# A change to a kernel

A Trainium2 kernel in raw Bass for eight cores. Each change is traced through the code before it is run; then its result is given, and at the end why.

## The inputs

From the reference program:

~~~python
D_MODEL = 1024
BATCH = 16
SEQ = 2048
DEPTH = 1
SB_HEADS = 8
SB_HEAD_DIM = 64
MLA_HEADS = 8
MLA_NOPE_DIM = 64
MLA_ROPE_DIM = 32
MLA_V_DIM = 64
Q_LORA_RANK = 384
KV_LORA_RANK = 256
D_FF = 2816
CONV_WIDTH = 3
BLOCK_Q = 128
ROPE_BASE = 10000.0
EPS = 1e-6
SB_WIDTH = SB_HEADS * SB_HEAD_DIM
MLA_WIDTH = MLA_HEADS * MLA_V_DIM
MIX_WIDTH = SB_WIDTH + MLA_WIDTH
IN_COLS = 3 * SB_WIDTH + Q_LORA_RANK + KV_LORA_RANK + MLA_ROPE_DIM
MLA_QK_DIM = MLA_NOPE_DIM + MLA_ROPE_DIM
def setup_inputs(seed: int = 0) -> dict:
    key = jax.random.key(seed)
    ks = jax.random.split(key, 20)
    f32 = jnp.float32
    def nrm(k, shape, fan_in):
        return jax.random.normal(k, shape, f32) * (fan_in ** -0.5)
    def gain(k, shape):
        return 1.0 + 0.02 * jax.random.normal(k, shape, f32)
    x = jax.random.normal(ks[0], (BATCH, SEQ, D_MODEL), f32)
    offset = jax.random.randint(ks[1], (BATCH, 1), 0, 1024, dtype=jnp.int32)
    positions = (jnp.arange(SEQ, dtype=jnp.int32)[None, :] + offset).astype(jnp.int32)
    return {
        "x": x,
        "positions": positions,
        "g_mix": gain(ks[2], (DEPTH, D_MODEL)),
        "w_in": nrm(ks[3], (DEPTH, D_MODEL, IN_COLS), D_MODEL),
        "g_cq": gain(ks[4], (DEPTH, Q_LORA_RANK)),
        "w_uq": nrm(ks[5], (DEPTH, Q_LORA_RANK, MLA_HEADS * MLA_QK_DIM), Q_LORA_RANK),
        "g_ckv": gain(ks[6], (DEPTH, KV_LORA_RANK)),
        "w_ukv": nrm(ks[7], (DEPTH, KV_LORA_RANK, MLA_HEADS * (MLA_NOPE_DIM + MLA_V_DIM)), KV_LORA_RANK),
        "g_sb_out": gain(ks[8], (DEPTH, SB_WIDTH)),
        "g_mla_out": gain(ks[9], (DEPTH, MLA_WIDTH)),
        "w_out": nrm(ks[10], (DEPTH, MIX_WIDTH, D_MODEL), MIX_WIDTH),
        "g_ffn": gain(ks[11], (DEPTH, D_MODEL)),
        "w_up": nrm(ks[12], (DEPTH, D_MODEL, 2 * D_FF), D_MODEL),
        "conv_w": nrm(ks[13], (DEPTH, CONV_WIDTH, 2 * D_FF), CONV_WIDTH),
        "conv_b": 0.01 * jax.random.normal(ks[14], (DEPTH, 2 * D_FF), f32),
        "w_down": nrm(ks[15], (DEPTH, D_FF, D_MODEL), D_FF),
        "g_final": gain(ks[16], (D_MODEL,)),
    }
~~~

## The kernel

This version passes the check below. Parts that the changes do not touch are left out, as marked.

~~~python
import contextlib
import math
import numpy as np
import ml_dtypes
import concourse.bass as bass
import concourse.mybir as mybir
from concourse.bass_utils import run_bass_kernel_spmd
F32 = mybir.dt.float32
BF16 = mybir.dt.bfloat16
I32 = mybir.dt.int32
U8 = mybir.dt.uint8
AF = mybir.ActivationFunctionType
ALU = mybir.AluOpType
D = 1024
NCORES = 8
EPS = 1e-6
DFF = 2816
NJ = DFF // 128
# ... lines 19 to 26 left out
class Arena:
    def __init__(self, ap, limit):
        self.ap, self.off, self.limit = ap, 0, limit
    def take(self, shape, dt):
        esz = {F32: 4, BF16: 2, I32: 4}[dt]
        free = 1
# ... lines 33 to 47 left out
        self.at = {}
    def use(self, key, bank, takers=1):
        self.filled[bank] += 1
        before = self.taken[bank]
        self.taken[bank] += takers
        self.at[key] = (bank, before, self.filled[bank], self.taken[bank])
class Tally:
    def __init__(self):
        self.n, self.at = 0, {}
    def add(self, key):
        self.n += 1
        self.at[key] = self.n
def build_program(S, NSEQ):
    NB = S // 128
    NT = S // 512
    NU = NSEQ * NT
# ... lines 64 to 66 left out
        return nc.dram_tensor(name, list(shape), dt, kind="ExternalInput").ap()
# ... lines 68 to 100 left out
    SBP = [sb_pieces(T) for T in range(NT)]
# ... lines 102 to 106 left out
    def y_mp(u):
        st = [] if 0 <= u < NU else [("none", -1, 0)] * 25
# ... lines 109 to 116 left out
    def y_up(u):
        st = [("hc", u, 0)] if u % NT else []
        for j in range(NJ + 1):
            if j < NJ:
                st.append(("ug", u, j))
            if j:
                st.append(("cv", u, j - 1))
            if j < NJ:
                st += [("uv", u, j), ("cg", u, j)]
            if j:
                st.append(("gt", u, j - 1))
        return st
    def y_dense(u):
        n, p, d = u + 1, u - 1, u - 2
# ... lines 131 to 149 stand in the diff
        def placed(items, cost):
            total = sum(cost) or 1
# ... lines 152 to 157 left out
        py = placed(ys, [COST.get(it[0], 1) for it in ys])
# ... lines 159 to 166 left out
    def x_ml(u):
        p = MLP[u % NT]
# ... lines 169 to 173 left out
    ORDER = y_dense(-1)
    for u in range(NU):
# ... lines 176 to 183 stand in the diff
    slab_no, slab_end, slab_src = {}, [], []
    sb_no, sb_list = {}, []
# ... lines 186 to 188 left out
    def ybank(key, takers=1):
        nonlocal ny
        bk.use(key, 5 + ny % 3, takers)
        ny += 1
    def slab(item, group, row, end):
        slab_no.setdefault(item, []).append(len(slab_end))
        slab_end.append(end)
        slab_src.append((group, row))
# ... lines 197 to 202 stand in the diff
            if s0 is not None:
                pair, hh, kb, ql = ps[s0]
# ... lines 205 to 207 left out
                if hh == 0 and kb == 4 * T + 3:
                    lkz_c.add((u, pair, 0))
                    lkz_c.add((u, pair, 1))
                    kv_no[(u, "s", pair)] = len(kv_end)
# ... lines 212 to 214 left out
        elif kind == "sb":
            ps = SBP[T]
            _, s1, s2, s3, s4 = lags(i, len(ps), 5)
# ... lines 218 to 242 left out
        elif kind in TRN:
            if kind == "norm":
                xseq.add((u, i))
# ... lines 246 to 249 left out
            xn_c.add((kind, u, i))
        elif kind in ("tr", "ctr", "otr", "htr"):
            ybank((u, kind, i))
        elif kind == "c":
# ... lines 254 to 261 stand in the diff
            ybank((u, "qk", i), 2 if i < 4 else 1)
        elif kind == "v":
# ... lines 264 to 266 left out
            ybank((u, "v", i))
# ... lines 268 to 282 left out
        elif kind in ("ug", "uv"):
# ... lines 284 to 286 left out
        elif kind in ("cg", "cv"):
# ... lines 288 to 297 left out
    at = bk.at
# ... lines 299 to 305 left out
    with contextlib.ExitStack() as es:
        def sbt(name, shape, dt):
            return es.enter_context(nc.sbuf_tensor(name, list(shape), dt))
        def sem(name):
            return es.enter_context(nc.semaphore(name))
# ... lines 311 to 315 left out
        stat = arena.take([128, 96], F32)
        so = [arena.take([128, 8], F32) for _ in range(4)]
        sc = [arena.take([128, 8], F32) for _ in range(2)]
        cos_t = [arena.take([128, NB, 16], F32) for _ in range(NSEQ)]
        sin_t = [arena.take([128, NB, 16], F32) for _ in range(NSEQ)]
        kr_tm = arena.take([128, 4, 32], F32)
# ... lines 322 to 336 left out
        o_sb = [arena.take([128, 4, 512], BF16) for _ in range(2)]
        o_ml = arena.take([128, 4, 512], BF16)
# ... lines 339 to 350 left out
        xt = [xt_flat[:, i * D:(i + 1) * D] for i in range(2)]
        oT = xt_flat.bitcast(BF16).rearrange("p (a b) -> p a b", a=8)
        x1 = arena.take([128, 4, D], F32)
# ... lines 354 to 367 left out
        junk = th[1].bitcast(BF16)
# ... lines 369 to 379 left out
        full = [sem("full%d" % i) for i in range(8)]
        free = [sem("free%d" % i) for i in range(8)]
        k_cbf, k_invf, k_cw, k_gmix, k_gcb, k_gob, k_gffn, k_gfin = (
            sem(n) for n in ("k_cbf", "k_invf", "k_cw", "k_gmix", "k_gcb", "k_gob", "k_gffn", "k_gfin"))
        k_qz, k_vone = sem("k_qz"), sem("k_vone")
        l_c = [sem("l_c%d" % i) for i in range(WSLOTS)]
        st_w = [sem("st_w%d" % i) for i in range(WSLOTS)]
        l_pos = sem("l_pos")
        l_w = [sem("l_w%d" % i) for i in range(WSLOTS)]
        l_k = [sem("l_k%d" % i) for i in range(2)]
        l_v = [sem("l_v%d" % i) for i in range(2)]
        l_xt = [sem("l_xt%d" % i) for i in range(2)]
        l_x1 = [sem("l_x1_%d" % i) for i in range(4)]
# ... lines 393 to 404 stand in the diff
        n_av = 0
        for u, what, p in a_list:
            T = u % NT
            if what == "s":
                pair, hh, kb, ql = SBP[T][p]
                end = (u, "o", pair) if kb == 0 and hh == 1 else None
            else:
                h, kb, ql = MLP[T][p]
                end = (u, "mo", h) if kb == 0 else None
# ... lines 414 to 418 left out
        def is_full(eng, key):
            i, _, n, _ = at[key]
            eng.wait_ge(full[i], n)
            return banks[i]
        def is_taken(eng, key):
            i, _, _, n = at[key]
            eng.wait_ge(free[i], n)
        def freed(key):
            return free[at[key][0]]
        def wait_sp(eng, u, p):
            eng.wait_ge(d_sp, sp_c.at[(u, p)])
# ... lines 430 to 456 left out
        def wait_conv(eng, u, j, half):
            b, T = divmod(u, NT)
            if T:
                eng.wait_ge((d_cg, d_cv)[half], (b * (NT - 1) + T - 1) * NJ + j + 1)
            else:
                is_taken(eng, (u, ("ug", "uv")[half], j))
        class Own:
            def __init__(self, eng, sem_):
                self.eng, self.sem, self.n = eng, sem_, 0
            def settle(self, ins):
                ins.then_inc(self.sem)
                self.n += 1
                self.eng.wait_ge(self.sem, self.n)
        def tensor_program(pe):
            pe.wait_ge(k_cbf, 16)
            def fill(key):
                i, n, _, _ = at[key]
                if n:
                    pe.wait_ge(free[i], n)
# ... lines 476 to 481 left out
            for it in ORDER:
# ... lines 483 to 485 left out
                if kind == "sa":
                    ps = SBP[T]
                    s0 = lags(i, len(ps), 1)[0]
                    if s0 is not None:
                        pair, hh, kb, ql = ps[s0]
# ... lines 491 to 502 left out
                elif kind == "sb":
                    ps = SBP[T]
                    _, _, s2, _, s4 = lags(i, len(ps), 5)
                    if s2 is not None:
                        pair, hh, kb, ql = ps[s2]
# ... lines 508 to 513 left out
                        if two:
                            pe.wait_ge(d_lks, lks_c.at[(u, s2 - 2)])
                            ins = pe.matmul(p[:, 0:n], lhsT=nones, rhs=LKS[(pair % 2) * 2 + hh][:, ql:512], start=False, stop=True, skip_group_check=True)
                        ins.then_inc(full[at[(u, "c", s2)][0]])
                    if s4 is not None:
                        pair, hh, kb, ql = ps[s4]
# ... lines 520 to 568 left out
                elif kind in ("tr", "otr", "htr"):
                    key = (u, kind, i)
                    src = {"tr": "norm", "otr": "on", "htr": "hn"}[kind]
                    ptr = fill(key)[:].bitcast(BF16)
                    pe.wait_ge(d_xn, xn_c.at[(src, u, i)])
# ... lines 574 to 577 left out
                elif kind == "c":
# ... lines 579 to 581 left out
                    pa, pb_ = fill((u, "ca", i)), fill((u, "cb", i))
# ... lines 583 to 586 left out
                    ins.then_inc(full[at[(u, "ca", i)][0]])
                    for kc in range(8):
                        ins = pe.matmul(pb_[:, 0:256], lhsT=hT[:, kc, i * 128:(i + 1) * 128], rhs=w1[:, kc, 80:336], start=(kc == 0), stop=(kc == 7))
                    ins.then_inc(full[at[(u, "cb", i)][0]])
# ... lines 591 to 628 left out
                elif kind == "mC":
# ... lines 630 to 633 left out
                    pe.wait_ge(d_kcp, kcp_c.at[(u, i)])
# ... lines 635 to 661 left out
                elif kind == "dn":
# ... lines 663 to 665 left out
                    if i == 0:
                        pe.wait_ge(d_gt, gt_c.at[(u, NJ - 1)])
                    p = fill((u, "dn", i))
                    for j in range(NJ):
                        ins = pe.matmul(p[:, 0:256], lhsT=gT[:, j, blk * 128:(blk + 1) * 128], rhs=wd[j // 11][:, j % 11, :], start=(j == 0), stop=(j == NJ - 1))
                    ins.then_inc(full[at[(u, "dn", i)][0]])
        def scalar_program(act):
            own = Own(act, s_act)
            def evac(key, dst, src, scale=None):
                is_full(act, key)
                if scale is None:
                    ins = act.activation(out=dst, in_=src, func=AF.Copy)
                else:
                    ins = act.activation(out=dst, in_=src, func=AF.Copy, scale=scale)
                ins.then_inc(freed(key))
# ... lines 681 to 689 stand in the diff
                b, T = divmod(u, NT)
                if kind == "sa":
                    ps = SBP[T]
                    s1 = lags(i, len(ps), 2)[1]
                    if s1 is not None:
# ... lines 695 to 699 left out
                        act.activation(out=e_sb[g % 2][:, 0:n], in_=p[:, 0:n], func=AF.Exp).then_inc(freed((u, "z", s1)))
                elif kind == "sb":
                    ps = SBP[T]
                    _, s1, _, s3, _ = lags(i, len(ps), 5)
                    if s3 is not None:
# ... lines 705 to 708 left out
                        act.activation(out=a_sb[k % 4][:, 0:n], in_=p[:, 0:n], func=AF.Exp).then_inc(freed((u, "c", s3)))
                    if s1 is not None:
# ... lines 711 to 713 left out
                        if g >= 3:
                            u3, p3 = sb_list[g - 3]
                            is_full(act, (u3, "c", p3))
                            if (u3, p3) in lks_c.at:
                                act.wait_ge(d_lks, lks_c.at[(u3, p3)])
                        act.activation(out=sp_sb[g % 3][:, 0:n], in_=e_sb[g % 2][:, 0:n], func=AF.Ln, bias=1.0).then_inc(d_sp)
                elif kind == "ma":
                    ps = MLP[T]
                    s1 = lags(i, len(ps), 2)[1]
                    if s1 is not None:
# ... lines 724 to 727 left out
                        act.activation(out=a_sb[k % 4][:, 0:n], in_=p[:, 0:n], func=AF.Exp, scale=MLA_SCALE).then_inc(freed((u, "mz", s1)))
                elif kind == "tab":
                    for bb in range(NSEQ):
# ... lines 731 to 760 stand in the diff
                    p = banks[at[key][0]]
# ... lines 762 to 771 stand in the diff
                    blk, g = divmod(i, 2)
                    m = u * 8 + i
# ... lines 774 to 777 left out
                    act.activation(out=qr, in_=qv[:, :, 64:96], func=AF.Copy).then_inc(d_qr)
                    if i >= 2:
                        is_full(act, (u, "mtr", i - 2))
# ... lines 781 to 787 stand in the diff
                    act.wait_ge(st_v, 16 * (u + 1))
                    act.wait_ge(st_k, 16 * (u + 1))
# ... lines 790 to 796 stand in the diff
                        for pair in range(4):
                            is_taken(act, (u, "o", pair))
                        for h in range(8):
# ... lines 800 to 816 stand in the diff
                    key = (u, "ug" if half == 0 else "uv", i)
                    cj = i * 2 + half
                    dst = (cg if half == 0 else cv)[i % 2]
                    p = is_full(act, key)
                    if u * NJ + i >= 2:
                        act.wait_ge(d_gt, u * NJ + i - 1)
                    act.activation(out=dst, in_=p[:], func=AF.Identity, scale=cw[:, cj, 2:3], bias=cw[:, cj, 3:4]).then_inc(d_lin)
                    if T < NT - 1:
                        if i == 0 and half == 0 and T:
                            act.wait_ge(d_hc, b * (NT - 1) + T)
                        act.activation(out=halo[:, cj, :], in_=p[:, 510:512], func=AF.Copy).then_inc(d_hal)
                elif kind == "gt":
                    wait_conv(act, u, i, 0)
# ... lines 830 to 843 stand in the diff
                is_full(dve, key)
                if scale is None:
                    ins = dve.tensor_copy(dst, src)
                else:
                    ins = dve.tensor_scalar(out=dst, in0=src, scalar1=scale, scalar2=None, op0=ALU.mult)
                ins.then_inc(freed(key))
            def evac_tr(key, dst, parts):
                p = banks[at[key][0]][:].bitcast(BF16)[:, 0:parts * 128]
# ... lines 852 to 857 stand in the diff
                return xn[xn_slot[k]]
            dve.wait_ge(k_gmix, 16)
            for it in ORDER:
                kind, u, i = it[0], it[1], it[2]
                b, T = divmod(u, NT)
                if kind == "sa":
                    ps = SBP[T]
                    s3 = lags(i, len(ps), 4)[3]
                    if s3 is not None:
                        pair, hh, kb, ql = ps[s3]
                        if kb > 0:
# ... lines 869 to 872 left out
                            if kb == 4 * T + 3:
                                dve.wait_ge(d_lkz, lkz_c.at[(u, pair, hh)])
                            else:
                                dve.wait_ge(d_lks, lks_c.at[(u, s3 - 2)])
                            mul(lk[:, ql:512], lk[:, ql:512], sp_sb[g % 3][:, 0:512 - ql], ALU.add).then_inc(d_lks)
                elif kind == "sb":
                    ps = SBP[T]
                    s4 = lags(i, len(ps), 5)[4]
                    if s4 is not None and ps[s4][1] == 1 and ps[s4][2] == 0:
                        pair = ps[s4][0]
                        if u >= 2 and pair == 0:
                            dve.wait_ge(d_xn, xn_c.at[("on", u - 2, 3)])
                        evac((u, "o", pair), o_sb[u % 2][:, :, pair * 128:(pair + 1) * 128], banks[4][:].rearrange("p (a b) -> p a b", a=4))
                elif kind == "mb":
                    ps = MLP[T]
                    s2 = lags(i, len(ps), 3)[2]
                    if s2 is not None and ps[s2][1] == 0:
# ... lines 890 to 892 left out
                        if u >= 1 and h == 0:
                            dve.wait_ge(d_xn, xn_c.at[("on", u - 1, 3)])
                        rs = rec[h % 4]
                        own.settle(dve.reciprocal(rs, ov[:, :, 64]))
                        mul(o_ml[:, :, h * 64:(h + 1) * 64], ov[:, :, 0:64], rs.unsqueeze(2).to_broadcast([128, 4, 64])).then_inc(freed(key))
                elif kind == "tab":
                    dve.wait_ge(k_invf, 16)
                    for bb in range(NSEQ):
                        dve.wait_ge(l_pos, 16 * (bb + 1))
                        own.settle(dve.tensor_copy(posf, posi))
                        own.settle(mul(ang, invf.unsqueeze(1).to_broadcast([128, NB, 16]), posf.unsqueeze(2).to_broadcast([128, NB, 16])))
                        for which, shift in ((0, 0.0), (1, 0.25)):
                            own.settle(dve.tensor_scalar(out=rt0, in0=ang, scalar1=1.0 / TWO_PI, scalar2=shift, op0=ALU.mult, op1=ALU.add))
                            own.settle(dve.tensor_copy(ki, rt0))
                            own.settle(dve.tensor_copy(rt0, ki))
                            if bb or which:
                                dve.wait_ge(d_trig, 2 * bb + which)
                            own.settle(dve.scalar_tensor_tensor(out=rt1, in0=rt0, scalar=-CW1, in1=ang, op0=ALU.mult, op1=ALU.add))
                            own.settle(dve.scalar_tensor_tensor(out=rt1, in0=rt0, scalar=-CW2, in1=rt1, op0=ALU.mult, op1=ALU.add))
# ... lines 912 to 931 stand in the diff
                        key = (u, nm, i)
                        p = is_full(dve, key)
# ... lines 934 to 945 stand in the diff
                    x1v, x2v = kr_tm[:, :, 0:16], kr_tm[:, :, 16:32]
                    mul(rq[0], x1v, cs)
                    own.settle(mul(rq[1], x2v, sn))
                    mul(kro[:, :, 0:16], rq[0], rq[1], ALU.subtract)
                    mul(rq[2], x2v, cs)
                    own.settle(mul(rq[3], x1v, sn))
                    mul(kro[:, :, 16:32], rq[2], rq[3], ALU.add).then_inc(d_kro)
                elif kind == "qk":
                    key = (u, "qk", i)
                    p = banks[at[key][0]]
# ... lines 956 to 966 stand in the diff
                    blk, g = divmod(i, 2)
                    m = u * 8 + i
# ... lines 969 to 978 left out
                    own.settle(mul(rq[3], qr[:, :, 0:16], sinb))
                    mul(qtm[s][:, :, 80:96], rq[2], rq[3], ALU.add).then_inc(d_qtm)
# ... lines 981 to 983 left out
                        if u:
                            dve.wait_ge(st_vm, 16 * u)
# ... lines 986 to 992 stand in the diff
                    dve.wait_ge(st_v, 16 * (u + 1))
                    dve.wait_ge(st_k, 16 * (u + 1))
# ... lines 995 to 1011 stand in the diff
                    key = (u, "op", i)
                    if half == 0:
                        dve.wait_ge(l_x1[blk], 16 * (u + 1))
# ... lines 1015 to 1029 stand in the diff
                    own.settle(mul(hc[:, :, 0], halo[:, :, 1], cw[:, :, 1]))
                    own.settle(mul(hc[:, :, 1], halo[:, :, 0], cw[:, :, 0]))
                    own.settle(mul(hc[:, :, 0], hc[:, :, 0], hc[:, :, 1], ALU.add))
                    mul(hc[:, :, 1], halo[:, :, 1], cw[:, :, 0]).then_inc(d_hc)
                    dve.wait_ge(d_hc, b * (NT - 1) + T)
                elif kind in ("cg", "cv"):
# ... lines 1036 to 1038 left out
                    dst = (cg if half == 0 else cv)[i % 2]
# ... lines 1040 to 1042 left out
                    dve.wait_ge(d_lin, lin_c.at[(u, i, half)])
                    if T < NT - 1:
                        dve.wait_ge(d_hal, hal_c.at[(u, i, half)])
                    own.settle(dve.scalar_tensor_tensor(out=dst[:, 1:512], in0=p[:, 0:511], scalar=w1, in1=dst[:, 1:512], op0=ALU.mult, op1=ALU.add))
                    ins = dve.scalar_tensor_tensor(out=dst[:, 2:512], in0=p[:, 0:510], scalar=w0, in1=dst[:, 2:512], op0=ALU.mult, op1=ALU.add)
                    ins.then_inc(freed(key))
                    if T:
                        is_taken(dve, key)
                        mul(dst[:, 0:2], dst[:, 0:2], hc[:, cj, :], ALU.add).then_inc(done)
                elif kind == "gt":
                    dve.wait_ge(d_th, u * NJ + i + 1)
                    s = i % 2
                    dve.scalar_tensor_tensor(out=cg[s], in0=th[s], scalar=1.0, in1=cg[s], op0=ALU.add, op1=ALU.mult).then_inc(d_sg)
                elif kind == "dn":
                    q, blk = divmod(i, 4)
                    key = (u, "dn", i)
                    p = is_full(dve, key)
                    xs = x1[:, blk, q * 256:(q + 1) * 256]
                    dve.scalar_tensor_tensor(out=xs, in0=p[:, 0:256], scalar=0.5, in1=xs, op0=ALU.mult, op1=ALU.add).then_inc(freed(key))
                elif kind == "en":
                    n = u * 4 + i
# ... lines 1064 to 1070 stand in the diff
            nw = 0
            def weights():
                nonlocal nw
# ... lines 1074 to 1083 left out
            for it in ORDER:
                kind, u, i = it[0], it[1], it[2]
                b, T = divmod(u, NT)
                if kind == "sa":
                    ps = SBP[T]
                    s0 = lags(i, len(ps), 1)[0]
                    if s0 is not None and ps[s0][1] == 0 and ps[s0][2] == 4 * T + 3:
                        pair = ps[s0][0]
                        gp = u * 4 + pair
                        if gp >= 2:
                            u2, pair2 = divmod(gp - 2, 4)
                            n2 = len(SBP[u2 % NT]) // 4
                            is_full(pool, (u2, "c", (pair2 + 1) * n2 - 2))
                            is_full(pool, (u2, "c", (pair2 + 1) * n2 - 1))
# ... lines 1098 to 1103 stand in the diff
                        pool.wait_ge(d_kro, u + 1)
                    if i >= 2:
                        is_full(pool, (u, "mtr", i - 2))
                    pool.tensor_copy(ktm[i % 2][:, :, 64:96], kro[:, blk, :].unsqueeze(1).to_broadcast([128, 4, 32])).then_inc(d_kcp)
                elif kind == "gt":
                    n = u * NJ + i
                    pool.wait_ge(d_sg, n + 1)
                    wait_conv(pool, u, i, 1)
                    pool.tensor_tensor(out=gT[:, i, :], in0=cg[i % 2], in1=cv[i % 2], op=ALU.mult).then_inc(d_gt)
                done.update(ends_of(it))
                weights()
        def sync_program(sp):
# ... lines 1116 to 1160 left out
            for it in ORDER:
# ... lines 1162 to 1164 left out
                if kind == "xload":
                    n = u * 4 + i
                    tb = T * 4 + i
                    if n >= 2:
                        sp.wait_ge(d_xn, xn_c.at[("norm", (n - 2) // 4, (n - 2) % 4)])
                    if i < 2 and u >= 3:
                        is_full(sp, (u - 3, "op", 7))
                    sp.dma_start(out=xt[n % 2], in_=x_d[b, tb * 128:(tb + 1) * 128, :]).then_inc(l_xt[n % 2], 16)
# ... lines 1173 to 1215 left out
                elif kind == "xl":
# ... lines 1217 to 1219 left out
                    sp.dma_start(out=x1[:, i, :], in_=x_d[b, tb * 128:(tb + 1) * 128, :]).then_inc(l_x1[i], 16)
                elif kind == "en":
                    tb = T * 4 + i
                    sp.wait_ge(d_y, u * 4 + i + 1)
                    sp.dma_start(out=out_d[b, tb * 128:(tb + 1) * 128, :], in_=x1[:, i, :]).then_inc(st_y[i], 16)
                done.update(ends_of(it))
                weights()
            for i in range(4):
                sp.wait_ge(st_y[i], 16 * NU)
# ... lines 1229 to 1286 left out
def kernel(**inputs):
    x = np.asarray(inputs["x"], np.float32)
    pos = np.asarray(inputs["positions"], np.int32)
    B, S, _ = x.shape
# ... lines 1291 to 1308 left out
~~~

## The check

Each version is built for the chip and then run in the instruction-level simulator with its race detector on. The run must end, and the outputs must be finite and agree with the reference within bounds. A version can fail by a data race, a semaphore race, a deadlock, NaN or inf, wrong values, a read of memory that it has not written, or a refusal by the build. The simulator fills memory that was never written with NaN and refuses most reads of bytes that still belong to an earlier tile. The race detector takes semaphore waits and drains, with what follows from them, as order. Queue order serves between TensorE's matmuls and transposes, except in the row-tile case below; on another engine it does not order a compute instruction's write after an earlier compute instruction's read, whatever the distance. It also counts as data races, when nothing orders them, two engines on one PSUM bank and 32-partition quadrant, reads included; two matmuls from different row tiles of one tiling mode into one bank and quadrant; and two Pool instructions in which different Q7 cores both read or both write the same 16 partitions, the cores being counted from each operand's start partition. A wait on an engine's compute instruction covers its earlier compute instructions. Most reads of SBUF or PSUM bytes last written under another tensor's name are refused, padding included.

## Change 1, to the kernel above

~~~diff
--- before.py
+++ after.py
@@ -131,19 +131,19 @@
         mp = y_mp(u)
         st = [("xload", n, 0), ("xload", n, 1)] + mp[:3] + [("dn", d, 0)] + mp[3:9] + [("dn", d, 1)] + mp[9:15]
         st += [("dn", d, 2)] + mp[15:] + [("dn", d, 3)]
-        st += [("dn", d, 4), ("norm", n, 0), ("xload", n, 2), ("dn", d, 5), ("tr", n, 0),
-               ("norm", n, 1), ("xload", n, 3), ("dn", d, 6), ("tr", n, 1), ("dn", d, 7),
+        st += [("qn", n, 0), ("dn", d, 4), ("qn", n, 1), ("norm", n, 0), ("xload", n, 2), ("dn", d, 5), ("tr", n, 0),
+               ("norm", n, 1), ("xload", n, 3), ("dn", d, 6), ("qn", n, 2), ("tr", n, 1), ("dn", d, 7), ("qn", n, 3),
                ("norm", n, 2), ("dn", d, 8), ("tr", n, 2), ("dn", d, 9), ("norm", n, 3), ("tab", n, 0), ("dn", d, 10),
-               ("tr", n, 3), ("dn", d, 11), ("dn", d, 12), ("dn", d, 13), ("c", n, 0), ("dn", d, 14),
-               ("en", d, 0), ("c", n, 1), ("ctr", n, 0), ("dn", d, 15), ("en", d, 1),
-               ("c", n, 2), ("ctr", n, 1), ("en", d, 2), ("c", n, 3), ("ctr", n, 2), ("en", d, 3)]
+               ("tr", n, 3), ("dn", d, 11), ("dn", d, 12), ("dn", d, 13), ("qe", d, 0), ("c", n, 0), ("dn", d, 14),
+               ("en", d, 0), ("qe", d, 1), ("c", n, 1), ("ctr", n, 0), ("dn", d, 15), ("en", d, 1), ("qe", d, 2),
+               ("c", n, 2), ("ctr", n, 1), ("en", d, 2), ("qe", d, 3), ("c", n, 3), ("ctr", n, 2), ("en", d, 3)]
         st += [("xl", p, i) for i in range(4)]
-        st += [("qk", n, 4), ("ctr", n, 3), ("on", p, 0), ("qk", n, 5), ("otr", p, 0),
-               ("krope", n, 0), ("on", p, 1), ("qk", n, 6), ("otr", p, 1), ("qk", n, 7), ("kstore", n, 0),
-               ("on", p, 2), ("op", p, 0), ("otr", p, 2), ("qk", n, 0), ("on", p, 3), ("op", p, 1),
+        st += [("qo", p, 0), ("qk", n, 4), ("ctr", n, 3), ("on", p, 0), ("qo", p, 1), ("qk", n, 5), ("otr", p, 0),
+               ("krope", n, 0), ("on", p, 1), ("qo", p, 2), ("qk", n, 6), ("otr", p, 1), ("qk", n, 7), ("kstore", n, 0),
+               ("on", p, 2), ("qo", p, 3), ("op", p, 0), ("otr", p, 2), ("qk", n, 0), ("on", p, 3), ("op", p, 1),
                ("otr", p, 3), ("qk", n, 1), ("op", p, 2), ("op", p, 3), ("op", p, 4), ("qk", n, 2), ("op", p, 5),
-               ("qk", n, 3), ("op", p, 6), ("hn", p, 0), ("op", p, 7), ("htr", p, 0),
-               ("hn", p, 1), ("v", n, 0), ("htr", p, 1), ("hn", p, 2), ("v", n, 1),
+               ("qh", p, 0), ("qk", n, 3), ("op", p, 6), ("hn", p, 0), ("qh", p, 1), ("op", p, 7), ("htr", p, 0),
+               ("hn", p, 1), ("qh", p, 2), ("v", n, 0), ("htr", p, 1), ("hn", p, 2), ("qh", p, 3), ("v", n, 1),
                ("htr", p, 2), ("hn", p, 3), ("v", n, 2), ("htr", p, 3), ("v", n, 3), ("vstore", n, 0)]
         return [it for it in st if 0 <= it[1] < NU and (it[0] != "tab" or it[1] == 0)]
     def woven(xs, ys):
@@ -176,8 +176,12 @@
         ORDER += woven(x_sb(u), y_dense(u))
         ORDER += woven(x_ml(u), y_up(u - 1) if u >= 1 else [])
     ORDER += y_dense(NU) + y_up(NU - 1) + y_dense(NU + 1)
+    def on_scalar(kind, u, i):
+        turn = {"mC": u, "qo": u + 1, "otr": u + 1, "qh": u + 1, "htr": u + 1}.get(kind, u - 1)
+        light = turn < 0 or turn >= NU or turn % NT < 2
+        return kind in ("c", "qe") or light and (kind in ("qn", "qo", "qh") or i % 2 == 0)
     bk = Banks()
-    xseq, sp_c, lks_c, lkz_c, kcp_c, xn_c, gt_c, lin_c, hal_c = (Tally() for _ in range(9))
+    xseq, sp_c, lks_c, lkz_c, kcp_c, xn_c, gt_c, lin_c, hal_c, ms_c, msv_c, rs_c = (Tally() for _ in range(12))
     xn_slot, xn_before = {}, {}
     xn_ring = []
     TRN = {"norm": "tr", "on": "otr", "hn": "htr"}
@@ -197,6 +201,9 @@
     for it in ORDER:
         kind, u, i = it[0], it[1], it[2]
         b, T = divmod(u, NT)
+        if kind in ("qn", "c", "qo", "qh", "qe"):
+            (ms_c if on_scalar(*it[:3]) else msv_c).add(it[:3])
+            rs_c.add(it[:3])
         if kind == "sa":
             ps = SBP[T]
             s0, _, _, s3 = lags(i, len(ps), 4)
@@ -254,8 +261,8 @@
             if i == 0:
                 slab(it, "c", 0, (u, "ca", 3))
                 slab(it, "c", 1, (u, "cb", 3))
-            ybank((u, "ca", i), 2)
-            ybank((u, "cb", i), 2)
+            ybank((u, "ca", i))
+            ybank((u, "cb", i))
         elif kind == "qk":
             if i % 2 == 0:
                 slab(it, "in", i // 2, (u, "qk", i + 1))
@@ -393,12 +400,11 @@
         st_k, st_v, st_km, st_vm = sem("st_k"), sem("st_v"), sem("st_km"), sem("st_vm")
         st_y = [sem("st_y%d" % i) for i in range(4)]
         s_act, s_dve = sem("s_act"), sem("s_dve")
-        d_rms, d_xn, d_crms, d_kro = (
-            sem(n) for n in ("d_rms", "d_xn", "d_crms", "d_kro"))
+        d_ms, d_msv, d_rs, d_krc, d_xn, d_kro = (sem(n) for n in ("d_ms", "d_msv", "d_rs", "d_krc", "d_xn", "d_kro"))
         d_trv, d_trig = sem("d_trv"), sem("d_trig")
         d_sp, d_lkz, d_lks, d_av = (sem(n) for n in ("d_sp", "d_lkz", "d_lks", "d_av"))
         d_qr, d_qtm, d_mcopy, d_kcp = (sem(n) for n in ("d_qr", "d_qtm", "d_mcopy", "d_kcp"))
-        d_oms, d_hms, d_yms, d_y = (sem(n) for n in ("d_oms", "d_hms", "d_yms", "d_y"))
+        d_y = sem("d_y")
         d_lin, d_cg, d_cv, d_th, d_sg, d_gt, d_hc, d_hal = (
             sem(n) for n in ("d_lin", "d_cg", "d_cv", "d_th", "d_sg", "d_gt", "d_hc", "d_hal"))
         a_end = []
@@ -681,9 +687,6 @@
             def evac_tr(key, dst, parts):
                 p = banks[at[key][0]][:].bitcast(BF16)[:, 0:parts * 128]
                 evac(key, dst, p.rearrange("p (a b) -> p a b", a=parts))
-            def rstd(dst, mid, src):
-                own.settle(act.activation(out=mid, in_=src, func=AF.Ln, bias=EPS))
-                return act.activation(out=dst, in_=mid, func=AF.Exp, scale=-0.5)
             act.wait_ge(k_cw, 16)
             for it in ORDER:
                 kind, u, i = it[0], it[1], it[2]
@@ -731,30 +734,25 @@
                         for which, dst in ((0, sin_t[bb]), (1, cos_t[bb])):
                             act.wait_ge(d_trv, 2 * bb + which + 1)
                             act.activation(out=dst, in_=rt1, func=AF.Sin).then_inc(d_trig)
-                elif kind == "norm":
+                elif kind == "qn" and on_scalar(kind, u, i):
                     n = xseq.at[(u, i)] - 1
                     c = (n % 8) * 4
-                    if u >= 3 and i == 0:
+                    if u >= 3:
                         act.wait_ge(d_sg, (u - 2) * NJ)
                     act.wait_ge(l_xt[n % 2], 16 * (n // 2 + 1))
-                    own.settle(act.activation(out=junk, in_=xt[n % 2], func=AF.Square, scale=D ** -0.5, accum_out=stat[:, c:c + 1]))
-                    rstd(stat[:, c + 2:c + 3], stat[:, c + 1:c + 2], stat[:, c:c + 1]).then_inc(d_rms)
-                elif kind == "tr" and i % 2 == 0:
+                    act.activation(out=junk, in_=xt[n % 2], func=AF.Square, scale=D ** -0.5, accum_out=stat[:, c:c + 1]).then_inc(d_ms)
+                elif kind == "tr" and on_scalar(kind, u, i):
                     evac_tr((u, "tr", i), hT[:, :, i * 128:(i + 1) * 128], 8)
                 elif kind == "c":
                     scs = sc[i % 2]
                     pa = is_full(act, (u, "ca", i))
-                    act.activation(out=junk[:, 0:384], in_=pa[:, 0:384], func=AF.Square, scale=384 ** -0.5, accum_out=scs[:, 0:1])
                     if u:
                         act.wait_ge(d_kro, u)
-                    act.activation(out=kr_tm[:, i, :], in_=pa[:, 384:416], func=AF.Copy).then_inc(freed((u, "ca", i)))
+                    act.activation(out=kr_tm[:, i, :], in_=pa[:, 384:416], func=AF.Copy).then_inc(d_krc)
+                    act.activation(out=junk[:, 0:384], in_=pa[:, 0:384], func=AF.Square, scale=384 ** -0.5, accum_out=scs[:, 0:1])
                     pb_ = is_full(act, (u, "cb", i))
-                    ins = act.activation(out=junk[:, 512:768], in_=pb_[:, 0:256], func=AF.Square, scale=256 ** -0.5, accum_out=scs[:, 1:2])
-                    ins.then_inc(freed((u, "cb", i)))
-                    is_cb = at[(u, "cb", i)]
-                    act.wait_ge(free[is_cb[0]], is_cb[3] - 1)
-                    rstd(scs[:, 4:6], scs[:, 2:4], scs[:, 0:2]).then_inc(d_crms)
-                elif kind == "ctr" and i % 2 == 0:
+                    act.activation(out=junk[:, 512:768], in_=pb_[:, 0:256], func=AF.Square, scale=256 ** -0.5, accum_out=scs[:, 1:2]).then_inc(d_ms)
+                elif kind == "ctr" and on_scalar(kind, u, i):
                     evac_tr((u, "ctr", i), cT[:, :, i * 128:(i + 1) * 128], 5)
                 elif kind == "qk":
                     key = (u, "qk", i)
@@ -762,10 +760,10 @@
                     if i < 4:
                         act.wait_ge(k_qz, 2)
                         evac(key, Qz[u % 2][0:64, 2 * i, :], p[0:64, :], SB_SCALE)
-                    elif i % 2 == 0:
+                    elif on_scalar(kind, u, i):
                         act.wait_ge(st_km, 16 * u) if u else None
                         evac(key, kst[:, i - 4, :], p[:])
-                elif kind == "v" and i % 2 == 0:
+                elif kind == "v" and on_scalar(kind, u, i):
                     key = (u, "v", i)
                     evac(key, vst[:, :, i * 128:(i + 1) * 128], banks[at[key][0]][:].rearrange("p (a b) -> p a b", a=4))
                 elif kind == "mB":
@@ -781,7 +779,7 @@
                     act.activation(out=qtm[s][:, :, 0:64], in_=qv[:, :, 0:64], func=AF.Copy).then_inc(freed((u, "mq", i)))
                     kvv = is_full(act, (u, "mkv", i))[:, :].rearrange("p (h d) -> p h d", h=4)
                     act.activation(out=ktm[s][:, :, 0:64], in_=kvv[:, :, 0:64], func=AF.Copy).then_inc(d_mcopy)
-                elif kind == "mC" and i % 2 == 0:
+                elif kind == "mC" and on_scalar(kind, u, i):
                     blk, g = divmod(i, 2)
                     key = (u, "mtr", i)
                     is_full(act, key)
@@ -790,7 +788,7 @@
                     ptr = banks[at[key][0]][:].bitcast(BF16)
                     act.activation(out=Qm[0:96, g * 4:g * 4 + 4, blk * 128:(blk + 1) * 128], in_=ptr[0:96, 0:512].rearrange("p (a b) -> p a b", a=4), func=AF.Copy)
                     act.activation(out=kmst[0:96, g * 4:g * 4 + 4, blk * 128:(blk + 1) * 128], in_=ptr[0:96, 512:1024].rearrange("p (a b) -> p a b", a=4), func=AF.Copy).then_inc(freed(key))
-                elif kind == "on":
+                elif kind == "qo" and on_scalar(kind, u, i):
                     if i == 0:
                         if u >= 1:
                             act.wait_ge(d_sg, u * NJ)
@@ -800,17 +798,14 @@
                             is_taken(act, (u, "mo", h))
                     sos = so[i]
                     act.activation(out=junk[:, 0:512], in_=o_sb[u % 2][:, i, :], func=AF.Square, scale=512 ** -0.5, accum_out=sos[:, 0:1])
-                    own.settle(act.activation(out=junk[:, 512:1024], in_=o_ml[:, i, :], func=AF.Square, scale=512 ** -0.5, accum_out=sos[:, 1:2]))
-                    rstd(sos[:, 4:6], sos[:, 2:4], sos[:, 0:2]).then_inc(d_oms)
-                elif kind == "otr" and i % 2 == 0:
+                    act.activation(out=junk[:, 512:1024], in_=o_ml[:, i, :], func=AF.Square, scale=512 ** -0.5, accum_out=sos[:, 1:2]).then_inc(d_ms)
+                elif kind == "otr" and on_scalar(kind, u, i):
                     evac_tr((u, "otr", i), oT[:, :, i * 128:(i + 1) * 128], 8)
-                elif kind == "hn":
-                    n = u * 4 + i
-                    c = 32 + (n % 4) * 4
+                elif kind == "qh" and on_scalar(kind, u, i):
+                    c = 32 + ((u * 4 + i) % 4) * 4
                     is_taken(act, (u, "op", 4 + i))
-                    own.settle(act.activation(out=junk, in_=x1[:, i, :], func=AF.Square, scale=D ** -0.5, accum_out=stat[:, c:c + 1]))
-                    rstd(stat[:, c + 2:c + 3], stat[:, c + 1:c + 2], stat[:, c:c + 1]).then_inc(d_hms)
-                elif kind == "htr" and i % 2 == 0:
+                    act.activation(out=junk, in_=x1[:, i, :], func=AF.Square, scale=D ** -0.5, accum_out=stat[:, c:c + 1]).then_inc(d_ms)
+                elif kind == "htr" and on_scalar(kind, u, i):
                     evac_tr((u, "htr", i), hF[:, :, i * 128:(i + 1) * 128], 8)
                 elif kind in ("cg", "cv"):
                     half = 0 if kind == "cg" else 1
@@ -830,14 +825,11 @@
                     if u * NJ + i >= 2:
                         act.wait_ge(d_sg, u * NJ + i - 1)
                     act.activation(out=th[i % 2], in_=cg[i % 2], func=AF.Tanh, scale=0.5).then_inc(d_th)
-                elif kind == "en":
-                    n = u * 4 + i
-                    c = 64 + (n % 4) * 4
-                    if i == 0:
-                        act.wait_ge(d_sg, (u + 1) * NJ)
+                elif kind == "qe":
+                    c = 64 + ((u * 4 + i) % 4) * 4
+                    act.wait_ge(d_sg, (u + 1) * NJ)
                     is_taken(act, (u, "dn", 12 + i))
-                    own.settle(act.activation(out=junk, in_=x1[:, i, :], func=AF.Square, scale=D ** -0.5, accum_out=stat[:, c:c + 1]))
-                    rstd(stat[:, c + 2:c + 3], stat[:, c + 1:c + 2], stat[:, c:c + 1]).then_inc(d_yms)
+                    act.activation(out=junk, in_=x1[:, i, :], func=AF.Square, scale=D ** -0.5, accum_out=stat[:, c:c + 1]).then_inc(d_ms)
         def vector_program(dve):
             own = Own(dve, s_dve)
             def evac(key, dst, src, scale=None):
@@ -852,6 +844,8 @@
                 evac(key, dst, p.rearrange("p (a b) -> p a b", a=parts))
             def mul(out, a, b_, op=ALU.mult):
                 return dve.tensor_tensor(out=out, in0=a, in1=b_, op=op)
+            def square(out, src, n, ms):
+                return dve.scalar_tensor_tensor(out=out, in0=src, scalar=1.0 / n, in1=src, op0=ALU.mult, op1=ALU.mult, accum_out=ms)
             def xn_free(k):
                 if xn_before[k] is not None:
                     is_full(dve, xn_before[k])
@@ -912,20 +906,27 @@
                             if which == 1:
                                 own.settle(dve.tensor_scalar(out=rt1, in0=rt1, scalar1=math.pi / 2, scalar2=None, op0=ALU.add))
                             dve.tensor_scalar(out=rt1, in0=rt1, scalar1=PI_SAFE, scalar2=-PI_SAFE, op0=ALU.min, op1=ALU.max).then_inc(d_trv)
+                elif kind == "qn" and not on_scalar(kind, u, i):
+                    n = xseq.at[(u, i)] - 1
+                    c = (n % 8) * 4
+                    dve.wait_ge(l_xt[n % 2], 16 * (n // 2 + 1))
+                    square(xn_free(("norm", u, i)), xt[n % 2], D, stat[:, c:c + 1]).then_inc(d_msv)
                 elif kind == "norm":
                     n = xseq.at[(u, i)] - 1
                     c = (n % 8) * 4
-                    dve.wait_ge(d_rms, n + 1)
                     dst = xn_free(it)
+                    dve.wait_ge(d_rs, rs_c.at[("qn", u, i)])
+                    if on_scalar("qn", u, i):
+                        dve.wait_ge(l_xt[n % 2], 16 * (n // 2 + 1))
                     dve.scalar_tensor_tensor(out=dst, in0=xt[n % 2], scalar=stat[:, c + 2:c + 3], in1=gmix, op0=ALU.mult, op1=ALU.mult).then_inc(d_xn)
-                elif kind == "tr" and i % 2 == 1:
+                elif kind == "tr" and not on_scalar(kind, u, i):
                     evac_tr((u, "tr", i), hT[:, :, i * 128:(i + 1) * 128], 8)
                 elif kind == "c":
                     n = u * 4 + i
                     scs = sc[i % 2]
                     if n == 0:
                         dve.wait_ge(k_gcb, 16)
-                    dve.wait_ge(d_crms, n + 1)
+                    dve.wait_ge(d_rs, rs_c.at[("c", u, i)])
                     if i >= 2:
                         is_full(dve, (u, "ctr", i - 2))
                     for nm, lo, hi, s_ in (("ca", 0, 384, 4), ("cb", 384, 640, 5)):
@@ -934,12 +935,12 @@
                         ins = dve.scalar_tensor_tensor(out=cn[i % 2][:, lo:hi], in0=p[:, 0:hi - lo], scalar=scs[:, s_:s_ + 1],
                                                        in1=gcb[:, lo:hi], op0=ALU.mult, op1=ALU.mult)
                         ins.then_inc(freed(key))
-                elif kind == "ctr" and i % 2 == 1:
+                elif kind == "ctr" and not on_scalar(kind, u, i):
                     evac_tr((u, "ctr", i), cT[:, :, i * 128:(i + 1) * 128], 5)
                 elif kind == "krope":
                     if u == 0:
                         dve.wait_ge(d_trig, 2 * NSEQ)
-                    is_taken(dve, (u, "ca", 3))
+                    dve.wait_ge(d_krc, u * 4 + 4)
                     if u:
                         dve.wait_ge(d_kcp, kcp_c.at[(u - 1, 7)])
                     cs, sn = cos_t[b][:, 4 * T:4 * T + 4, :], sin_t[b][:, 4 * T:4 * T + 4, :]
@@ -956,11 +957,11 @@
                     if i < 4:
                         dve.wait_ge(k_qz, 2)
                         evac(key, Qz[u % 2][64:128, 2 * i + 1, :], p[64:128, :], SB_SCALE)
-                    elif i % 2 == 1:
+                    elif not on_scalar(kind, u, i):
                         if u:
                             dve.wait_ge(st_km, 16 * u)
                         evac(key, kst[:, i - 4, :], p[:])
-                elif kind == "v" and i % 2 == 1:
+                elif kind == "v" and not on_scalar(kind, u, i):
                     key = (u, "v", i)
                     evac(key, vst[:, :, i * 128:(i + 1) * 128], banks[at[key][0]][:].rearrange("p (a b) -> p a b", a=4))
                 elif kind == "mB":
@@ -986,7 +987,7 @@
                     dve.wait_ge(d_mcopy, m + 1)
                     kvv = banks[at[key][0]][:, :].rearrange("p (h d) -> p h d", h=4)
                     dve.tensor_copy(vmst4[:, g * 4:g * 4 + 4, blk, 0:64], kvv[:, :, 64:128]).then_inc(freed(key))
-                elif kind == "mC" and i % 2 == 1:
+                elif kind == "mC" and not on_scalar(kind, u, i):
                     blk, g = divmod(i, 2)
                     key = (u, "mtr", i)
                     is_full(dve, key)
@@ -995,17 +996,26 @@
                     ptr = banks[at[key][0]][:].bitcast(BF16)
                     dve.tensor_copy(Qm[0:96, g * 4:g * 4 + 4, blk * 128:(blk + 1) * 128], ptr[0:96, 0:512].rearrange("p (a b) -> p a b", a=4))
                     dve.tensor_copy(kmst[0:96, g * 4:g * 4 + 4, blk * 128:(blk + 1) * 128], ptr[0:96, 512:1024].rearrange("p (a b) -> p a b", a=4)).then_inc(freed(key))
+                elif kind == "qo" and not on_scalar(kind, u, i):
+                    if i == 0:
+                        for pair in range(4):
+                            is_taken(dve, (u, "o", pair))
+                        for h in range(8):
+                            is_taken(dve, (u, "mo", h))
+                    dst = xn_free(("on", u, i))
+                    square(dst[:, 0:512], o_sb[u % 2][:, i, :], 512, so[i][:, 0:1])
+                    square(dst[:, 512:1024], o_ml[:, i, :], 512, so[i][:, 1:2]).then_inc(d_msv)
                 elif kind == "on":
                     if u == 0 and i == 0:
                         dve.wait_ge(k_gob, 16)
                     sos = so[i]
-                    dve.wait_ge(d_oms, u * 4 + i + 1)
                     dst = xn_free(it)
+                    dve.wait_ge(d_rs, rs_c.at[("qo", u, i)])
                     for half, src in ((0, o_sb[u % 2]), (1, o_ml)):
                         ins = dve.scalar_tensor_tensor(out=dst[:, half * 512:(half + 1) * 512], in0=src[:, i, :], scalar=sos[:, 4 + half:5 + half],
                                                        in1=gob[:, half * 512:(half + 1) * 512], op0=ALU.mult, op1=ALU.mult)
                     ins.then_inc(d_xn)
-                elif kind == "otr" and i % 2 == 1:
+                elif kind == "otr" and not on_scalar(kind, u, i):
                     evac_tr((u, "otr", i), oT[:, :, i * 128:(i + 1) * 128], 8)
                 elif kind == "op":
                     half, blk = divmod(i, 4)
@@ -1015,15 +1025,19 @@
                     p = is_full(dve, key)
                     xs = x1[:, blk, half * 512:(half + 1) * 512]
                     mul(xs, p[:], xs, ALU.add).then_inc(freed(key))
+                elif kind == "qh" and not on_scalar(kind, u, i):
+                    c = 32 + ((u * 4 + i) % 4) * 4
+                    is_taken(dve, (u, "op", 4 + i))
+                    square(xn_free(("hn", u, i)), x1[:, i, :], D, stat[:, c:c + 1]).then_inc(d_msv)
                 elif kind == "hn":
                     n = u * 4 + i
                     if n == 0:
                         dve.wait_ge(k_gffn, 16)
                     c = 32 + (n % 4) * 4
-                    dve.wait_ge(d_hms, n + 1)
                     dst = xn_free(it)
+                    dve.wait_ge(d_rs, rs_c.at[("qh", u, i)])
                     dve.scalar_tensor_tensor(out=dst, in0=x1[:, i, :], scalar=stat[:, c + 2:c + 3], in1=gffn, op0=ALU.mult, op1=ALU.mult).then_inc(d_xn)
-                elif kind == "htr" and i % 2 == 1:
+                elif kind == "htr" and not on_scalar(kind, u, i):
                     evac_tr((u, "htr", i), hF[:, :, i * 128:(i + 1) * 128], 8)
                 elif kind == "hc":
                     dve.wait_ge(d_hal, (b * (NT - 1) + T) * NJ * 2)
@@ -1064,7 +1078,7 @@
                     if n == 0:
                         dve.wait_ge(k_gfin, 16)
                     c = 64 + (n % 4) * 4
-                    dve.wait_ge(d_yms, n + 1)
+                    dve.wait_ge(d_rs, rs_c.at[("qe", u, i)])
                     dve.scalar_tensor_tensor(out=x1[:, i, :], in0=x1[:, i, :], scalar=stat[:, c + 2:c + 3], in1=gfin, op0=ALU.mult, op1=ALU.mult).then_inc(d_y)
         def pool_program(pool):
             done = set()
@@ -1098,6 +1112,21 @@
                             pool.wait_ge(d_lks, lks_c.at[(u2, (pair2 + 1) * n2 - 3)])
                         for hh in range(2):
                             pool.memset(LKS[(pair % 2) * 2 + hh], 0.0).then_inc(d_lkz)
+                elif kind in ("qn", "qo", "qh", "qe", "c"):
+                    if kind == "qn":
+                        ms = stat[:, ((xseq.at[(u, i)] - 1) % 8) * 4:]
+                    elif kind in ("qh", "qe"):
+                        ms = stat[:, (32 if kind == "qh" else 64) + ((u * 4 + i) % 4) * 4:]
+                    elif kind == "qo":
+                        ms = so[i]
+                    else:
+                        ms = sc[i % 2]
+                    src, dst = (ms[:, 0:2], ms[:, 4:6]) if kind in ("qo", "c") else (ms[:, 0:1], ms[:, 2:3])
+                    if on_scalar(kind, u, i):
+                        pool.wait_ge(d_ms, ms_c.at[it])
+                    else:
+                        pool.wait_ge(d_msv, msv_c.at[it])
+                    pool.tensor_scalar(out=dst, in0=src, scalar1=EPS, scalar2=-0.5, op0=ALU.add, op1=ALU.pow).then_inc(d_rs)
                 elif kind == "mB":
                     blk, g = divmod(i, 2)
                     if i == 0:
~~~

### Trace

1. The hunks, in order.
 - `y_dense`: adds items qn, qo, qh, qe before norm, on, hn, en.
 - `on_scalar` and the tallies ms_c, msv_c, rs_c; ORDER counts for d_ms, d_msv, d_rs.
 - ca and cb: takers go from 2 to 1.
 - Semaphores: d_rms, d_crms, d_oms, d_hms, d_yms out; d_ms, d_msv, d_rs, d_krc in.
 - ACT: `rstd` and its settles go; squares write `junk` and increment d_ms; evacuations follow `on_scalar`.
 - DVE: `square` into an xn slot, incrementing d_msv; consumers wait on d_rs; krope waits on d_krc.
 - Pool: `tensor_scalar` add then pow, on stat, so, sc.

2. Are the counters right? ms_c, msv_c and rs_c are filled in ORDER. ACT increments d_ms once per scalar item ("c" on its second square, "qo" on its second), DVE increments d_msv once per other item, and Pool alone increments d_rs, once per item in ORDER. The first three are qn(0,0)=1, qn(0,1)=2, qn(0,2)=3. The items are triples, so `ms_c.at[it]` and `it[:3]` agree. Each counter has one incrementing engine, so no semaphore race appears.

3. One taker for ca and cb. ACT no longer increments free, so could PE refill a bank that ACT still reads? DVE frees ca only after `dve.wait_ge(d_rs, rs_c.at[("c", u, i)])`. Pool's d_rs follows d_ms, which sits on ACT's last read of cb and covers the Copy and Square of ca. The same chain keeps ACT and DVE off one bank at once.

4. krope formerly waited for ca(3). It now has `dve.wait_ge(d_krc, u * 4 + 4)`: 4 for u=0, 32 for u=7, matching four Copies per unit. ACT's overwrite of kr_tm keeps its `d_kro` wait.

5. sc[i % 2]: c(u,2) rewrites sc[0] after c(u,0). In ybank order ca0, cb0, ca1, cb1, the last is at least the third fill after ca0. With three banks, PE has waited for DVE's release of ca0 before ca2 is full. cb0's bank recurs no later than ca2. ACT waits for ca2 and cb2 before d_ms, so Pool's write to columns 4:6 also follows DVE's reads.

6. stat and so. qn number n reuses a column after eight; l_xt for n follows sync's wait on norm n-2, hence the older d_rs. qh waits for op(u,4+i), which DVE adds after the previous unit's hn. qe waits likewise on dn 12+i. so[i] is reused after `is_taken` of mo, whose h=0 evacuation waited for `xn_c.at[("on", u - 1, 3)]`. Pool's reads and DVE's reads lie behind each.

7. `junk` is th[1]. Does any square run before the gate's reads of th[1] end? A light qn waits `(u - 2) * NJ` from u=3, with y_up(0..u-3) finished. On a heavy turn qn is on DVE, so "c" loses that wait. But qe(n-3,0) stands before c(n,0) and waits `(n - 2) * NJ`; for n=3 this is NJ, exactly y_up(0). Below n=3 no gate has run. qo waits `u * NJ`, and a light qh follows it in the same turn.

8. The settles removed with `rstd` also separated successive junk writes. At the start ACT runs qn(0,0) then qn(0,1), both writing all of junk, with only l_xt between. Is this a race? It is a write after a write from one engine, and nothing reads junk. The stated rule denies queue order for a write after an earlier read. Same-engine write after write is not named, and the Trainium skill's PSUM page describes the ScalarE queue as strict FIFO, though that alone speaks of issue. No wait closes this place; it remains open.

9. DVE squares use the future xn slot. NT is 4, so heavy turns are 2, 3, 6 and 7. `xn_free(("norm", u, i))` waits on the slot's previous transpose, then norm overwrites after d_rs, which covers the square. The ring's length is in left-out lines. With two slots, qn(n,1) needs the previous hn's transpose, qn(n,2) needs tr(n,0), which precedes it, and qn(n,3) needs tr(n,1), also earlier. qo2 after otr0, qo3 after otr1, qh2 after htr0 and qh3 after htr1 also fit.

10. Data for the early squares. qh(p,0) follows op5 and needs op4; qh1 needs op5; qh2 comes after op7; qh3 needs op7. qe0 follows dn13 and needs dn12, and qe3 follows dn15. xload(n,2) follows norm(n,0), before qn(n,2). In its new branch Pool blocks only on an item ACT or DVE reaches at the same ORDER position, so no cycle shows there.

11. Waits lost as evacuations move. On a heavy turn ACT skips st_km at qk and st_k, st_v at mC. At u=4, qk is heavy (turn 3) while mC is light (turn 4), so ACT writes kmst without its own st_km wait. ACT still waits `st_k, 16 * (u + 1)`; that store carries kst written by DVE after `st_km, 16 * u`, so the order follows, given that kstore waits for qk (its lines are left out). qk(u), v(u) and mC(u-1) share turn u-1, so each writing engine has made the older st_k and st_v waits.

12. oT overlays xt. An otr evacuation follows PE's wait on d_xn of "on", later on DVE than every norm, which covers ACT's qn reads through d_rs. norm on the scalar path gains its own l_xt wait.

13. Operands. Pool's add and pow run on fp32 SBUF columns from partition 0, with no PSUM operand; different columns are read and written. `square` gives bf16 output with fp32 accum_out; both inputs share a start partition. The sum is x²/n, and (ms+EPS)^-0.5 replaces Exp(-0.5·Ln). The Trainium skill does not say whether pow is accepted on Pool; nothing printed refuses it.

14. Weighing. No cross-engine access was found unordered and no cycle appears. The riskiest new access is the repeated unsettled write of junk on ACT (step 8): certain to occur, but of a kind the stated detector rule does not name. The riskiest cross-engine case, "c" into th[1] on heavy turns, is closed by qe's `act.wait_ge(d_sg, (u + 1) * NJ)`. The forecast is a pass, with a data race on junk as the main alternative.

Verdict before the run: it passes the check (chance of passing: 62 in 100).

### Result

The version was refused by the build.

~~~text
AssertionError: tensor_scalar on nc.gpsimd: op0=add and op1=pow must each be one of bypass, add, subtract, mult, max, min, is_equal, is_gt, is_ge, is_le, is_lt, the Pool engine's TENSOR_SCALAR op set (neuron-cc: NCC_IXCG966 "Instruction engine check failed (Pool)"; a bit-vector op pair is a Vector-engine-only form there, NCC_IBIR766). not_equal and the bit-vector ops run on nc.vector.tensor_scalar; divide, pow, mod and abs_max on neither engine's tensor_scalar
  line 1325, in kernel: _PROG_CACHE[key] = build_program(S, nseq)
  line 1262, in build_program: block.gpsimd(pool_program)
  line 1129, in pool_program: pool.tensor_scalar(out=dst, in0=src, scalar1=EPS, scalar2=-0.5, op0=ALU.add, op1=ALU.pow).then_inc(d_rs)
~~~

## Why change 1 failed

Another version passed the same check. Against the failing version:

~~~diff
--- before.py
+++ after.py
@@ -180,6 +180,7 @@
         turn = {"mC": u, "qo": u + 1, "otr": u + 1, "qh": u + 1, "htr": u + 1}.get(kind, u - 1)
         light = turn < 0 or turn >= NU or turn % NT < 2
         return kind in ("c", "qe") or light and (kind in ("qn", "qo", "qh") or i % 2 == 0)
+    RSTD = {"norm": "qn", "on": "qo", "hn": "qh", "en": "qe", "c": "c"}
     bk = Banks()
     xseq, sp_c, lks_c, lkz_c, kcp_c, xn_c, gt_c, lin_c, hal_c, ms_c, msv_c, rs_c = (Tally() for _ in range(12))
     xn_slot, xn_before = {}, {}
@@ -203,7 +204,8 @@
         b, T = divmod(u, NT)
         if kind in ("qn", "c", "qo", "qh", "qe"):
             (ms_c if on_scalar(*it[:3]) else msv_c).add(it[:3])
-            rs_c.add(it[:3])
+        if kind in ("norm", "c", "on", "hn", "en"):
+            rs_c.add((RSTD[kind], u, i))
         if kind == "sa":
             ps = SBP[T]
             s0, _, _, s3 = lags(i, len(ps), 4)
@@ -677,6 +679,20 @@
                     ins.then_inc(full[at[(u, "dn", i)][0]])
         def scalar_program(act):
             own = Own(act, s_act)
+            squares = 0
+            def square(**k):
+                nonlocal squares
+                if squares:
+                    act.wait_ge(d_ms, squares)
+                squares += 1
+                return act.activation(func=AF.Square, **k)
+            def rstd(k, t, w):
+                if on_scalar(*k):
+                    act.wait_ge(d_ms, ms_c.at[k])
+                else:
+                    act.wait_ge(d_msv, msv_c.at[k])
+                own.settle(act.activation(out=t[:, w:2 * w], in_=t[:, 0:w], func=AF.Ln, bias=EPS))
+                act.activation(out=t[:, 2 * w:3 * w], in_=t[:, w:2 * w], func=AF.Exp, scale=-0.5).then_inc(d_rs)
             def evac(key, dst, src, scale=None):
                 is_full(act, key)
                 if scale is None:
@@ -740,7 +756,15 @@
                     if u >= 3:
                         act.wait_ge(d_sg, (u - 2) * NJ)
                     act.wait_ge(l_xt[n % 2], 16 * (n // 2 + 1))
-                    act.activation(out=junk, in_=xt[n % 2], func=AF.Square, scale=D ** -0.5, accum_out=stat[:, c:c + 1]).then_inc(d_ms)
+                    square(out=junk, in_=xt[n % 2], scale=D ** -0.5, accum_out=stat[:, c:c + 1]).then_inc(d_ms)
+                elif kind == "norm":
+                    c = ((xseq.at[(u, i)] - 1) % 8) * 4
+                    rstd(("qn", u, i), stat[:, c:c + 4], 1)
+                elif kind in ("hn", "en"):
+                    c = (32 if kind == "hn" else 64) + ((u * 4 + i) % 4) * 4
+                    rstd(("qh" if kind == "hn" else "qe", u, i), stat[:, c:c + 4], 1)
+                elif kind == "on":
+                    rstd(("qo", u, i), so[i], 2)
                 elif kind == "tr" and on_scalar(kind, u, i):
                     evac_tr((u, "tr", i), hT[:, :, i * 128:(i + 1) * 128], 8)
                 elif kind == "c":
@@ -749,9 +773,10 @@
                     if u:
                         act.wait_ge(d_kro, u)
                     act.activation(out=kr_tm[:, i, :], in_=pa[:, 384:416], func=AF.Copy).then_inc(d_krc)
-                    act.activation(out=junk[:, 0:384], in_=pa[:, 0:384], func=AF.Square, scale=384 ** -0.5, accum_out=scs[:, 0:1])
+                    square(out=junk[:, 0:384], in_=pa[:, 0:384], scale=384 ** -0.5, accum_out=scs[:, 0:1])
                     pb_ = is_full(act, (u, "cb", i))
                     act.activation(out=junk[:, 512:768], in_=pb_[:, 0:256], func=AF.Square, scale=256 ** -0.5, accum_out=scs[:, 1:2]).then_inc(d_ms)
+                    rstd(("c", u, i), scs, 2)
                 elif kind == "ctr" and on_scalar(kind, u, i):
                     evac_tr((u, "ctr", i), cT[:, :, i * 128:(i + 1) * 128], 5)
                 elif kind == "qk":
@@ -797,14 +822,14 @@
                         for h in range(8):
                             is_taken(act, (u, "mo", h))
                     sos = so[i]
-                    act.activation(out=junk[:, 0:512], in_=o_sb[u % 2][:, i, :], func=AF.Square, scale=512 ** -0.5, accum_out=sos[:, 0:1])
+                    square(out=junk[:, 0:512], in_=o_sb[u % 2][:, i, :], scale=512 ** -0.5, accum_out=sos[:, 0:1])
                     act.activation(out=junk[:, 512:1024], in_=o_ml[:, i, :], func=AF.Square, scale=512 ** -0.5, accum_out=sos[:, 1:2]).then_inc(d_ms)
                 elif kind == "otr" and on_scalar(kind, u, i):
                     evac_tr((u, "otr", i), oT[:, :, i * 128:(i + 1) * 128], 8)
                 elif kind == "qh" and on_scalar(kind, u, i):
                     c = 32 + ((u * 4 + i) % 4) * 4
                     is_taken(act, (u, "op", 4 + i))
-                    act.activation(out=junk, in_=x1[:, i, :], func=AF.Square, scale=D ** -0.5, accum_out=stat[:, c:c + 1]).then_inc(d_ms)
+                    square(out=junk, in_=x1[:, i, :], scale=D ** -0.5, accum_out=stat[:, c:c + 1]).then_inc(d_ms)
                 elif kind == "htr" and on_scalar(kind, u, i):
                     evac_tr((u, "htr", i), hF[:, :, i * 128:(i + 1) * 128], 8)
                 elif kind in ("cg", "cv"):
@@ -824,12 +849,14 @@
                     wait_conv(act, u, i, 0)
                     if u * NJ + i >= 2:
                         act.wait_ge(d_sg, u * NJ + i - 1)
+                    if i == 1 and squares:
+                        act.wait_ge(d_ms, squares)
                     act.activation(out=th[i % 2], in_=cg[i % 2], func=AF.Tanh, scale=0.5).then_inc(d_th)
                 elif kind == "qe":
                     c = 64 + ((u * 4 + i) % 4) * 4
                     act.wait_ge(d_sg, (u + 1) * NJ)
                     is_taken(act, (u, "dn", 12 + i))
-                    act.activation(out=junk, in_=x1[:, i, :], func=AF.Square, scale=D ** -0.5, accum_out=stat[:, c:c + 1]).then_inc(d_ms)
+                    square(out=junk, in_=x1[:, i, :], scale=D ** -0.5, accum_out=stat[:, c:c + 1]).then_inc(d_ms)
         def vector_program(dve):
             own = Own(dve, s_dve)
             def evac(key, dst, src, scale=None):
@@ -1112,21 +1139,6 @@
                             pool.wait_ge(d_lks, lks_c.at[(u2, (pair2 + 1) * n2 - 3)])
                         for hh in range(2):
                             pool.memset(LKS[(pair % 2) * 2 + hh], 0.0).then_inc(d_lkz)
-                elif kind in ("qn", "qo", "qh", "qe", "c"):
-                    if kind == "qn":
-                        ms = stat[:, ((xseq.at[(u, i)] - 1) % 8) * 4:]
-                    elif kind in ("qh", "qe"):
-                        ms = stat[:, (32 if kind == "qh" else 64) + ((u * 4 + i) % 4) * 4:]
-                    elif kind == "qo":
-                        ms = so[i]
-                    else:
-                        ms = sc[i % 2]
-                    src, dst = (ms[:, 0:2], ms[:, 4:6]) if kind in ("qo", "c") else (ms[:, 0:1], ms[:, 2:3])
-                    if on_scalar(kind, u, i):
-                        pool.wait_ge(d_ms, ms_c.at[it])
-                    else:
-                        pool.wait_ge(d_msv, msv_c.at[it])
-                    pool.tensor_scalar(out=dst, in0=src, scalar1=EPS, scalar2=-0.5, op0=ALU.add, op1=ALU.pow).then_inc(d_rs)
                 elif kind == "mB":
                     blk, g = divmod(i, 2)
                     if i == 0:
~~~

The new Pool branch for "qn", "qo", "qh", "qe" and "c" computes the reciprocal root with `pool.tensor_scalar(out=dst, in0=src, scalar1=EPS, scalar2=-0.5, op0=ALU.add, op1=ALU.pow).then_inc(d_rs)`. The rule comes from the message: in `tensor_scalar` on Pool each op must be one of bypass, add, subtract, mult, max, min and the listed compares. `ALU.add` is in that set and `ALU.pow` is not. The message adds that pow runs on neither engine's `tensor_scalar`, so the Vector engine would not take it either. The call raises while `pool_program` is being traced, likely at the first such item, qn(0,0). No semaphore value matters.

The earlier kernel had no such op: its `rstd` on the Scalar engine used `AF.Ln` with bias EPS, then `AF.Exp` with scale -0.5.

The passing version deletes the Pool branch and brings that pair back in a new `rstd`, which waits on `d_ms` or `d_msv`, settles the Ln and increments `d_rs` on the Exp. `rs_c` is now counted at norm, c, on, hn and en, where the Scalar engine issues it. This cures the fault, since the same quantity is computed with operations the passing code already used.

On a chip. The build refuses this version, so no program exists and nothing reaches a chip.

The trace in hindsight. Step 13 went wrong. It quoted add and pow and closed on "nothing printed refuses it", so the absence of a rule was taken as legality. What the code did show is that pow was new: the removed `rstd` reached the power -0.5 through Ln and Exp, and no other printed instruction used `ALU.pow`. The weighing then left it out of the risks.

Step 8 found a real gap and kept it open, and the forecast named it as the main alternative to a pass; the refusal by the build came before any race could be tested. The old kernel put an `own.settle` or a wait after its junk squares. The passing version does not have this gap: `square` waits `act.wait_ge(d_ms, squares)`. Step 7 asked only whether squares follow the gate's reads of `th[1]`, not whether the Tanh into `th[1]` follows a square; the passing version adds `if i == 1 and squares:` there. Whether the detector would have reported either is not run.

To carry over. When a change moves arithmetic to another engine and brings in an ALU op that the passing code never used, check that op against that engine's accepted set; where no page gives the set, keep a refusal by the build among the main risks.
